# A change to a kernel

A Trainium2 kernel in raw Bass. Each change is traced through the code before it is run; then its result is given, and at the end why.

## The inputs

From the reference program:

~~~python
D_MODEL = 1024
BATCH = 1
SEQ = 512
DEPTH = 2
RET_HEADS = 4
RET_DK = 128
RET_DV = 128
FOX_HEADS = 8
FOX_DH = 64
D_FF = 2816
CHUNK = 128
Q_BLOCK = 128
ROPE_BASE = 10000.0
EPS = 1e-6
RET_QK = RET_HEADS * RET_DK
RET_V = RET_HEADS * RET_DV
FOX_W = FOX_HEADS * FOX_DH
IN_SPLITS = (RET_QK, RET_QK, RET_V, RET_V, FOX_W, FOX_W, FOX_W, FOX_HEADS, D_MODEL, D_MODEL)
IN_COLS = sum(IN_SPLITS)
BLOCK = 128
NORM_EPS = 1e-6
SWA_WINDOW = 128
SWA_HEADS = 4
SWA_KV_HEADS = 2
SWA_HEAD_DIM = 64
CONV_WIDTH = 256
CONV_K = 3
MLA_HEADS = 4
MLA_Q_RANK = 256
MLA_KV_RANK = 128
MLA_NOPE_DIM = 64
MLA_ROPE_DIM = 32
MLA_V_DIM = 64
ROPE_THETA = 10000.0
SB_HEADS = 4
SB_HEAD_DIM = 64
GROUP_WIDTH = 256
N_GROUPS = 4
D_MIX = GROUP_WIDTH * N_GROUPS
A_Q = SWA_HEADS * SWA_HEAD_DIM
A_KV = SWA_KV_HEADS * SWA_HEAD_DIM
SB_W = SB_HEADS * SB_HEAD_DIM
D_IN = int(sum(IN_SIZES))
SPLIT_IDX = [int(v) for v in np.cumsum(IN_SIZES)[:-1]]
_drawn_inputs = setup_inputs
def setup_inputs(seed=0):
    out = dict(first_inputs(seed))
    for name, value in second_inputs(seed + 1).items():
        if name != "x":
            out[name + "_2"] = value
    return out
def setup_inputs(seed=0):
    import zlib
    import numpy as np
    out = dict(_drawn_inputs(seed))
    spreads = {}
    factors = {'ret_norm': 3.362,
     'norm_ffn2': 2.733,
     'attn_sinks_2': 8.0,
     'conv_b_2': 8.0,
     'mla_q_norm_2': 5.922,
     'mla_kv_norm_2': 3.596}
    for name, (base, spread) in spreads.items():
        noise = np.random.default_rng([zlib.crc32(name.encode()), seed]).standard_normal(out[name].shape)
        drawn = base * np.exp(spread * noise) if base else spread * noise
        out[name] = __import__('jax').numpy.asarray(drawn.astype(out[name].dtype))
    for name, factor in factors.items():
        out[name] = (out[name] * factor).astype(out[name].dtype)
    return out
~~~

## The kernel

This version passes the check below. Parts that the changes do not touch are left out, as marked.

~~~python
from contextlib import ExitStack
import numpy as np
import concourse.bass as bass
import concourse.mybir as mybir
F32 = mybir.dt.float32
F32R = mybir.dt.float32r
I32 = mybir.dt.int32
BF16 = mybir.dt.bfloat16
ALU = mybir.AluOpType
ACT = mybir.ActivationFunctionType
AX_X = mybir.AxisListType.X
P = 128
D, S, DEPTH, F = 1024, 512, 2, 2816
KD = D // P
TT = S // P
# ... lines 16 to 76 left out
C_ID, C_ONE, C_NONE, C_NTRI, C_KEEP = 0, 128, 256, 384, 512
# ... lines 78 to 98 left out
class Steps:
    def __init__(self, sem, *names, started=0):
        self.sem, self.names, self.n, self.started = sem, names, len(names), started
    def at(self, round_, name):
        return self.sem, round_ * self.n + (self.names.index(name) + 1 + self.started)
    def before(self, round_):
        return self.sem, round_ * self.n + self.started
def build(nc, stream, x_in, vec, const, mask, decay, rope, ff_w, pos, rows, out):
    ctx = ExitStack()
    with ctx:
# ... lines 109 to 112 left out
        def sem(name):
            return ctx.enter_context(nc.semaphore(name))
        bank = [ctx.enter_context(nc.psum_tensor(f"bank{i}", [P, S], F32)) for i in range(8)]
# ... lines 116 to 120 left out
        spread_low = sb("spread_low", [P, S], F32R, spread_mem)
        gap("spread", S * 4, spread_mem)
        spread_high = sb("spread_high", [P, S], F32R, spread_mem)
# ... lines 124 to 126 left out
        diag = sb("diag", [P, S])
# ... lines 128 to 146 left out
        ident, ones = cst[:, C_ID:C_ID + P], cst[:, C_ONE:C_ONE + P]
# ... lines 148 to 207 left out
        m1, sw = diag, ssq
# ... lines 209 to 255 left out
        cxs = diag
# ... lines 257 to 313 left out
        ginv = sb("ginv", [P, 4, TT], F32, out_mem)
# ... lines 315 to 348 left out
        chain = Steps(sem("chain_dve"), "RC", "H", "L", "DH", "DG", "RB")
# ... lines 350 to 353 left out
        ffs = Steps(sem("forget_dve"), "H", "L", "Z", "ZB", "LF", "C", "CH", "CL0", "CL1")
# ... lines 355 to 358 left out
        ret_sc, ret_pv, ret_tr = (Steps(sem(f"ret_{k}_pe"), "P") for k in ("scores", "values", "turned"))
        ret = Steps(sem("ret_dve"), "Q", "QC", "QS", "QR", "K", "KC", "KS", "KR", "G0", "P0", "P1", "P2", "P3", "G1")
        ret_end = Steps(ret.sem, "Q", "QC", "QS", "QR", "K", "KC", "KS", "KR", "P0", "P1", "P2", "P3", "G0", "G1")
        ret_n = Steps(sem("ret_norm_dve"), "RC", "N0", "N1", "N2", "N3")
# ... lines 363 to 367 left out
        fx_s = [Steps(sem(f"fox_scores_{e}_pe"), "P") for e in "ab"]
        fx_v = Steps(sem("fox_values_pe"), "P")
        fx_t = [Steps(sem(f"fox_turned_{e}_pe"), "T0", "T1", "T2") for e in "ab"]
        fx_q = Steps(sem("fox_qk_dve"), "Q", "K")
        fx_p = Steps(sem("fox_rest_dve"), "QA", "QB", "CA", "CB", "KA", "KB")
        fx_r = Steps(sem("fox_qk_act"), "QA", "QB", "RA", "RB", "KA", "GA", "KB", "GB")
        fx_m = [Steps(sem(f"fox_max_{e}_dve"), "M", "N") for e in "ab"]
        fx_n = [Steps(sem(f"fox_normed_{e}_dve"), "R1", "R0", "N") for e in "ab"]
        fx_o = [Steps(sem(f"fox_turned_{e}_dve"), "E") for e in "ab"]
        fx_l = Steps(sem("fox_out_dve"), "YL")
        fx_x = [Steps(sem(f"fox_exp_{e}_act"), "X1", "X0") for e in "ab"]
        fx_c = [Steps(sem(f"fox_turned_{e}_act"), "E0", "E2") for e in "ab"]
        fx_h = Steps(sem("fox_out_act"), "YH")
        mrg_d = Steps(sem("merge_dve"), "G", "R", "F", "M", "L")
        mrg_a = Steps(sem("merge_act"), "SR", "SF", "MH")
        trig = Steps(sem("trig_dve"), "F", "A", *[f"{w}{i}" for w in "sc" for i in range(7)])
        trig_act = Steps(sem("trig_act"), "SIN0", "SIN1", "COS")
        pj = Steps(sem("proj_dve"), "T0", "T1", "T2", "T3", "Q0", "Q1", "KV", "AK", "A0", "A1", "D0", "D1", "E0", "E1")
        lat_pe = Steps(sem("latent_pe"), "COL", "BC")
        lat = Steps(sem("latent_dve"), "SUM", "I", "H", "L", "QH", "GQ", "KH", "GK", "N0", "N1", "L0", "NK", "L1", "LK")
        lat_act = Steps(sem("latent_act"), "S0", "S1", "SK", "DQ", "DK", "H0", "H1", "HK")
        mla = Steps(sem("mla_q_dve"), "Z", "KC", "KM", "KR", *[f"{w}{h}" for h in range(MH) for w in "CSR"])
        mla_act = Steps(sem("mla_q_act"), "KV", "KW", *[f"{w}{h}" for h in range(MH) for w in "PVW"])
        key_pe = Steps(sem("mla_turned_pe"), "T")
        nope_pe = Steps(sem("mla_keys_pe"), "N")
        kv = Steps(sem("mla_kv_dve"), "V0", "V1")
        kv_act = Steps(sem("mla_kv_act"), "C1", "C2", "C3", "N0", "N1", "N2", "N3")
        conv = Steps(sem("conv_dve"), "C", "X", "U", "A", "B", "D", "G", "Y")
        mla_sc = Steps(sem("mla_scores_pe"), "SC")
        mla_mx = Steps(sem("mla_max_dve"), "M", "N")
        mla_ex = Steps(sem("mla_exp_act"), "X")
        mla_pe = Steps(sem("mla_turned_probs_pe"), "T0", "T1", "T2")
        mla_v = Steps(sem("mla_values_pe"), "V", "B")
        mla_y = Steps(sem("mla_values_act"), "Y")
        mla_o = Steps(sem("mla_out_dve"), "O0", "O1")
        mla_dve = Steps(sem("mla_values_dve"), "E", "R")
        mla_ev = Steps(sem("mla_turned_probs_act"), "E0", "E2")
        swa_hi = Steps(sem("swa_operands_act"), "K", "Q0", "Q1")
        swa_lo = Steps(sem("swa_operands_dve"), "K", "Q0", "Q1")
        stick_hi = Steps(sem("stick_operands_act"), "Q0", "K0", "Q1", "K1")
        stick_lo = Steps(sem("stick_operands_dve"), "Q0", "K0", "Q1", "K1")
        swa_sc = Steps(sem("swa_scores_pe"), "SC")
        swa_mx = Steps(sem("swa_max_dve"), "M", "S", "N")
        swa_ex = Steps(sem("swa_exp_act"), "X", "K")
        swa_pe = Steps(sem("swa_turned_probs_pe"), "T0", "T1")
        swa_v = Steps(sem("swa_values_pe"), "V", "B")
        swa_y = Steps(sem("swa_values_act"), "Y")
        swa_o = Steps(sem("swa_out_dve"), "O0", "O1")
        swa_dve = Steps(sem("swa_values_dve"), "E", "Q", "R")
        swa_ev = Steps(sem("swa_turned_probs_act"), "E0")
        sb_sc = Steps(sem("stick_scores_pe"), "Z")
        sb_ln = Steps(sem("stick_log_act"), "AB", "EX", "LN")
        sb_keep = Steps(sem("stick_log_dve"), "S0", "S1", "K0", "S2", "K1", "K2")
        sb_hi = Steps(sem("stick_rounded_act"), "H0", "H1", "H2")
        sb_lo = Steps(sem("stick_rest_dve"), "LS0", "L0", "L1", "L2", "LS")
        sb_pe = Steps(sem("stick_values_pe"), "A", "V")
# ... lines 424 to 430 stand in the diff
        gate_y = Steps(sem("gated_dve"), "Y")
        gate_h = Steps(sem("gated_hi_act"), "H")
        gate_l = Steps(sem("gated_lo_dve"), "L")
        sqrt_set = sem("sqrt_set_act")
        x_tr = Steps(sem("x_turned_pe"), "T")
        x_tok = Steps(sem("x_turned_act"), "E")
        rows_in = sem("rows_in")
        out_pe = Steps(sem("out_pe"), "T0", "T1", "T2")
        out_sq = Steps(sem("out_squares_act"), "H", "Q0", "Q1", "Q2", "Q3")
        out_sd = Steps(sem("out_std_act"), "SD")
        out_rest = Steps(sem("out_rest_dve"), "B")
        post = Steps(sem("post_dve"), "RC", "Z0", "Z1", "X")
        next_sq = Steps(sem("next_act"), "Q", "SD")
        next_h = Steps(sem("next_dve"), "RC", "H")
        next_tr = Steps(sem("next_turned_pe"), "T")
        next_hi = Steps(sem("next_hi_act"), "A", "B")
        next_lo = Steps(sem("next_lo_dve"), "A", "B")
        HEAD_AT = ((2, 0), (3, 0), (2, 128), (4, 0))
        FOX_AT = ((3, 256), (3, 0), (2, 0), (4, 0))
        HALVES = (slice(0, FDH), slice(FDH, P))
        FOX_KEYS = ((6, (0, 1, 3, 6)), (7, (2, 4, 7, 9)), (5, (5, 8)))
        KEYS_AT = (0, 512, 1024, 896)
        VALUES = (1, 2)
        HEAD_OUT = 2 * P
        KEY_ROWS = slice(64, 64 + KR_W)
        FIRST_BLOCK = (0, 1, 3, 6)
        STICK_AT = (0, 512, 1024, 896)
        SWA_BANKS = (2, 3)
        STICK = ((0, 0), (1, 0), (2, 0), (1, 384))
        STICK_BANKS = ((2, 3, 4), (1, 5, 0))
        PIECES = ((0, 0, 512), (1, 512, 512), (2, 1024, 256))
        FILL_BANK = (0, 1, 0, 1, 0, 1, 0, 1, 7, 7, 7, 7, 7, 6)
        CONV_TILES = 3 * (CONV_W // P)
        GROUP_BANKS = ((4, 5), (0, 1), (2, 3))
        OUT_BANKS = ((4, 5, 6, 7), (0, 1, 2, 3))
        X_TURNED = ((0, 1, 2), (3, 4, 5), (6, None, 7))
        OFF = (0, 512, 896, 1152)
        FIRST_BANKS = ((4, 5), (4, 0))
        def rest_done(d):
            rest = KF - KT_MAJOR
            return range(d * rest // UNITS, (d + 1) * rest // UNITS)
        block = ctx.enter_context(nc.Block())
        @block.sync
        def _(sp):
            sp.dma_start(raw[:, 0, :], stream[0]).then_inc(raw_in[0], 16)
            sp.dma_start(vecs[:], vec).then_inc(vec_in, 16)
            sp.dma_start(raw[:, 1, :], stream[1]).then_inc(raw_in[1], 16)
            for i in range(X_PARTS // 2, X_PARTS):
                d = slice(i * KD // X_PARTS, (i + 1) * KD // X_PARTS)
                sp.dma_start(x[:, d, :], x_in[:, d, :]).then_inc(x_part[i], 16)
            sp.dma_start(cst[:], const).then_inc(const_in, 16)
            sp.dma_start(mask32[:], mask).then_inc(mask_in, 16)
            sp.dma_start(posi[:], pos).then_inc(pos_in, 16)
            with sp.Fori(1, N_PANELS // RAW_SLOTS) as g:
                for n in range(RAW_SLOTS):
                    sp.wait_ge(split_lo, g * RAW_SLOTS + (n + 1 - RAW_SLOTS))
# ... lines 487 to 496 left out
        def _(pe):
# ... lines 498 to 513 left out
            def chain_col(n, b):
                pe.wait_ge(*acc.at(n * KD + KD - 1, "ACC"))
                for t in range(TT):
                    last = pe.matmul(bank[b][:, t:t + 1], ssq[:, t * P:(t + 1) * P], ones[:, 0:1],
                                     start=True, stop=True)
                last.then_inc(chain_col_pe.sem, 1)
            def spread(o, high, low):
                pe.matmul(o[:], minus[:, 0:P], high, start=True, stop=False)
                return pe.matmul(o[:], minus[:, 0:P], low, start=False, stop=True)
            def chain_bc(n, b):
                pe.wait_ge(*chain.at(n, "DG"))
                spread(bank[b], spread_high[:], spread_low[:]).then_inc(chain_bc_pe.sem, 1)
# ... lines 526 to 604 left out
            def ret_turn(it):
                pe.wait_ge(*ret_n.at(it, "N3"))
                for t in range(TT):
                    last = pe.transpose(bank[5][:, t * P:(t + 1) * P], yn[:, t * P:(t + 1) * P], ident)
# ... lines 609 to 656 left out
            def fox_transposes(it, e):
                pe.wait_ge(*fx_n[e].at(it, "N"))
                for b, blocks in FOX_KEYS:
                    for j, blk in enumerate(blocks):
                        last = pe.transpose(bank[b][:, j * P:(j + 1) * P], fp[:, e, blk * P:(blk + 1) * P], ident)
# ... lines 662 to 711 left out
            def transposes(p_, sem_):
                for b, blocks in ((6, (6, 7, 8, 9)), (7, (0, 3, 4, 5)), (5, (1, 2))):
                    for j, blk in enumerate(blocks):
                        last = pe.transpose(bank[b][:, j * P:(j + 1) * P], p_[:, blk * P:(blk + 1) * P], ident)
# ... lines 716 to 742 left out
            def mix_out(l, n, idx):
                for d in range(KD):
# ... lines 745 to 747 left out
                    for k in range(KD):
                        if d == 0:
                            pe.wait_ge(*mrg_d.at(l * KD + k, "L"))
# ... lines 751 to 774 left out
            def back(o, values, copied, pair):
                pe.wait_ge(*copied.at(pair, "Y"))
                for t in range(TT):
                    last = pe.transpose(o[:, t * P:(t + 1) * P], yv[:, t * P:(t + 1) * P], ident)
# ... lines 779 to 802 left out
            def swa_turn(m, h):
                for b, blocks in ((6, (4, 5, 6, 7)), (7, (1, 2, 3))):
                    for j, blk in enumerate(blocks):
                        last = pe.transpose(bank[b][:, j * P:(j + 1) * P], pr[:, h % 2, blk * P:(blk + 1) * P], ident)
# ... lines 807 to 829 left out
            def stick_after(m, h):
                it = m * BH + h
                for i in range(TT):
# ... lines 833 to 836 left out
                    for j in range(i, TT) if i else (0, 1, 3, 2):
                        if i == 0 and j < TT - 1:
                            pe.wait_ge(*sb_lo.at(it, f"L{j}"))
# ... lines 840 to 857 left out
            def bank_free(m, c):
                it = m * 2
                gate0 = m * KD
                free = (pj.at(m, "E0"), pj.at(m, "E1"), conv.at(it, "C"), conv.at(it, "X"), conv.at(it, "G"),
                        conv.at(it + 1, "C"), conv.at(it + 1, "X"), conv.at(it + 1, "G"),
# ... lines 863 to 868 left out
            def hybrid(m):
                q0 = At(0, SECOND + m * LAYER2)
                def turn_x(batch):
# ... lines 872 to 878 left out
                    for i in range(KD // 2):
                        last = pe.transpose(bank[4][:, i * P:(i + 1) * P],
                                            x[:, c * (KD // 2) + i, t * P:(t + 1) * P], ident)
                    last.then_inc(x_tr.sem, 1)
                def sums(p):
# ... lines 884 to 887 left out
                    for i, src in enumerate((ssq[:], x2[:, 0, :])):
                        for t in range(TT):
                            c = i * TT + t
                            last = pe.matmul(bank[0][:, c:c + 1], src[:, t * P:(t + 1) * P], ones[:, 0:1],
# ... lines 892 to 904 left out
                for t in range(TT):
                    last = pe.transpose(bank[7][0:KEY_ROWS.stop, t * P:(t + 1) * P],
                                        vtm[:, t, TM_COLS - KEY_ROWS.stop:TM_COLS], ident)
# ... lines 908 to 911 left out
                pe.wait_ge(*lat.at(m, "SUM"))
                pe.wait_ge(*lat_act.at(m, "SK"))
                for i, src in enumerate((qsq[:, 0, :], ksq[:])):
                    for t in range(TT):
                        c = i * TT + t
                        last = pe.matmul(bank[4][:, c:c + 1], src[:, t * P:(t + 1) * P], ones[:, 0:1],
# ... lines 918 to 922 left out
                spread(bank[5], diag_q[:], low_q[:])
                spread(bank[6], diag_k[:], low_k[:]).then_inc(lat_pe.sem, 1)
# ... lines 925 to 1001 left out
                    turn_x(batches[1])
                    if h % 2:
                        swa_values(m, h // 2)
                    turn_x(batches[2])
                for h in range(BH):
                    it = m * BH + h
                    if h == 0:
                        fill(m, MH + SWH)
                        back(bank[6], swa_v, swa_y, m * 2 + 1)
                        pe.wait_ge(*gate_in.at(m * KD + 1, "G"))
                        stick_scores(m, 1)
                    stick_after(m, h)
                    if h < BH - 1:
                        fill(m, MH + SWH + 1 + h)
                    else:
                        pe.wait_ge(*gn.at(m, "SUM"))
                        pe.wait_ge(*sb_dve.at(m * BH + 2, "T"))
                        for t in range(TT):
                            last = pe.matmul(bank[4][:, t:t + 1], cgs[:, t * P:(t + 1) * P], ones[:, 0:1],
                                             start=True, stop=True)
                        last.then_inc(gn_pe.sem, 1)
                        fill(m, 12)
                    if h < BH - 2:
                        pe.wait_ge(*sb_dve.at(it, "T"))
                        stick_scores(m, h + 2)
                    pe.wait_ge(*(sb_act.at(it - 1, "O") if h else swa_o.at(m * 2 + 1, "O1")))
                    stick_values(m, h)
                def turn(y, i):
                    pe.wait_ge(*gn.at(m, f"N{i}"))
                    for c in range(2):
                        for t in range(TT):
                            last = pe.transpose(bank[GROUP_BANKS[i][c]][:, t * P:(t + 1) * P],
                                                y[:, t, c * P:(c + 1) * P], ident)
                    last.then_inc(gn_pe.sem, 1)
                pe.wait_ge(*sb_dve.at(m * BH + BH - 1, "T"))
                pe.wait_ge(*gn.at(m, "C"))
                turn(y_swa, 0)
                turn(y_mla, 1)
                fill(m, 13)
                turn(y_sb, 2)
                def by_token(o, t, k, yh, yl, at, c, first, last):
                    tok = slice(t * P, (t + 1) * P)
                    pe.matmul(o, yh[:, k, tok], wh[:, at.slot, c], start=first, stop=False)
                    pe.matmul(o, yl[:, k, tok], wh[:, at.slot, c], start=False, stop=False)
                    return pe.matmul(o, yh[:, k, tok], wl[:, at.slot, c], start=False, stop=last)
                w0 = q0 + BT_WOUT
                pe.wait_ge(*gate_in.at(m * KD + KD - 1, "G"))
                for j, k in enumerate(READY):
                    at, c = w0 + j // 2, slice(j % 2 * S, (j % 2 + 1) * S)
                    if j % 2 == 0:
                        panel_ready(at)
                    pe.wait_ge(*gate_l.at(m * KD + j, "L"))
                    for t in range(TT):
                        last = by_token(bank[OUT_BANKS[0][t]][:], t, k, ygh, ygl, at, c, j == 0, j == KD - 1)
                    if j % 2 == 1:
                        last.then_inc(panel_done, 1)
# ... lines 1058 to 1064 stand in the diff
                    pe.wait_ge(*next_h.at(t, "H"))
                    for c in range(2):
                        for i in range(KD // 2):
                            d = c * (KD // 2) + i
                            last = pe.transpose(bank[OUT_BANKS[c][t]][:, i * P:(i + 1) * P],
                                                hn[:, t % 2, d * P:(d + 1) * P], ident)
                    last.then_inc(next_tr.sem, 1)
                for group in ((0,), (1,), (2, 3)) if m < DEPTH - 1 else ((0,), (1,), (2,), (3,)):
                    for j, k in enumerate(READY):
                        at, c = w0 + KD // 2 + j // 2, slice(j % 2 * S, (j % 2 + 1) * S)
                        if group == (0,) and j % 2 == 0:
                            panel_ready(at)
                        for t in group:
                            last = by_token(bank[OUT_BANKS[1][t]][:], t, k, ygh, ygl, at, c, j == 0, j == KD - 1)
                            if t < TT - 1 and j == KD - 1:
                                last.then_inc(out_pe.sem, 1)
                        if t == TT - 1 and j % 2 == 1:
                            last.then_inc(panel_done, 1)
                        if m < DEPTH - 1 and t == TT - 1 and j in (1, 5):
                            turn_next(j // 4)
                if m == DEPTH - 1:
                    return
                first, rest = range(KD // 2), range(KD // 2, KD)
                for t, tiles, turned in ((0, first, None), (1, first, None), (0, rest, 2), (1, rest, None),
                                         (2, first, 3), (2, rest, None), (3, first, None), (3, rest, None)):
                    pe.wait_ge(*next_lo.at(t, "AB"[tiles is rest]))
                    for k in tiles:
                        at = q0 + LAYER2 + k // 2
                        panel_ready(at)
                        c = slice(k % 2 * S, k % 2 * S + TM_COLS)
                        last = by_token(bank[4 + t][:, 0:TM_COLS], t, k, xh, xl, at, c, k == 0, k == KD - 1)
                        if t == TT - 1 and k % 2 == 1:
                            last.then_inc(panel_done, 1)
                    if turned:
                        turn_next(turned)
            pe.wait_ge(warm_set, 1)
            for _ in range(5):
                pe.matmul(bank[7][:], rstd[:, 0:P], rstd[:], start=True, stop=True)
            for l in range(DEPTH):
                p0 = At(l * (LAYER1 // SLOTS), 0)
                ffn_in(l * 2, l * 3, p0, FIRST_BANKS[0])
                ffn_out(l * 2, p0 + FFN_IN)
                n = l * 3 + 1
                for t in range(TT):
                    pe.wait_ge(*resid.at(n * KD + t, "X"))
                def chain_steps(p):
                    if p == 0:
                        chain_col(n, 0)
                    elif p == 2:
                        chain_bc(n, 1)
                token_major(p0 + AT_RV, (4, 5, 6, 7), S, lambda k: x_ready(n, k), after_panel=chain_steps)
                pe.wait_ge(*chain.at(n, "RB"))
                token_major(p0 + AT_FV, (0, 1, 2, 3), S)
                pe.wait_ge(*tm.at(l, "RV3"))
                pe.wait_ge(*ffs.at(l, "L"))
                for k in range(KD):
# ... lines 1121 to 1139 left out
        def _(act):
# ... lines 1141 to 1145 left out
            def squares(n, after=None):
                for d in range(KD):
# ... lines 1148 to 1150 left out
                    act.activation((sq, diag)[d % 2][:], x[:, d, :], ACT.Square).then_inc(prep_sq.sem, 1)
# ... lines 1152 to 1219 left out
            def fox_keys(it, e):
                act.wait_ge(*fx_q.at(it, "K"))
                for dst in khl, kgh:
                    act.activation(dst[HALVES[e], e, :], k32[HALVES[e], :], ACT.Copy).then_inc(fx_r.sem, 1)
# ... lines 1224 to 1310 left out
            def stick_logs(m, h):
# ... lines 1312 to 1320 left out
                act.activation(buf, buf, ACT.Ln, bias=ones[:, 0:1]).then_inc(sb_ln.sem, 1)
# ... lines 1322 to 1327 left out
            def hybrid(m):
# ... lines 1329 to 1355 left out
                for i, (name, dst) in enumerate((("N0", cqh[:, 0, :]), ("N1", cqh[:, 1, :]), ("NK", ckh[:]))):
                    act.wait_ge(*lat.at(m, name))
                    act.activation(dst, cn[:, i % 2, :], ACT.Copy).then_inc(lat_act.sem, 1)
# ... lines 1359 to 1382 left out
                def values_copied(values, st, pair):
                    act.wait_ge(*values.at(pair, "V"))
                    act.activation(yv[:], bank[5][:], ACT.Copy).then_inc(st.sem, 1)
                def rounded(st, dst, src):
                    act.activation(dst, src, ACT.Copy).then_inc(st.sem, 1)
# ... lines 1388 to 1422 left out
                for h in range(SWH):
# ... lines 1424 to 1441 left out
                    elif h == 2:
                        act.wait_ge(*conv.at(m * 2 + 1, "Y"))
                        for i, dst in enumerate((cgs, cxs)):
                            act.activation(dst[:], y_conv[:, i, :], ACT.Square).then_inc(gn_act.sem, 1)
# ... lines 1446 to 1475 left out
                act.wait_ge(*gn.at(m, "C"))
# ... lines 1477 to 1573 left out
            for l in range(DEPTH):
# ... lines 1575 to 1585 left out
                for p in range(1, KD):
                    high(p0 + AT_RV + p + LEAD)
                act.wait_ge(*ffs.at(l, "ZB"))
                act.activation(fa[0:FF_W], fz[0:FF_W], ACT.Abs).then_inc(ffs_act.sem, 1)
                act.wait_ge(*ffs_act.at(l, "ABS"))
                act.activation(fa[0:FF_W], fa[0:FF_W], ACT.Exp, scale=-1.0).then_inc(ffs_act.sem, 1)
                act.wait_ge(*ffs_act.at(l, "EXP"))
                act.activation(fa[0:FF_W], fa[0:FF_W], ACT.Ln, bias=ones[0:FF_W, 0:1]).then_inc(ffs_act.sem, 1)
                for h in range(RH):
                    high(p0 + AT_RG + h + LEAD)
                    act.wait_ge(*rg.at(l * RH + h, "T"))
                    act.activation(rgs[:, h, :], tg[:], ACT.Silu).then_inc(rg_act.sem, 1)
                retention(l, p0 + AT_RET)
                forgetting(l, p0 + AT_FOX)
                merge(l, p0 + AT_MERGE)
                squares(l * 3 + 2, lambda d: high(p0 + AT_WOUT + d + LEAD))
                high(p0 + AT_FFN2 + LEAD)
                chain_std(l * 3 + 2, 6)
                ffn_in(l * 2 + 1, p0 + AT_FFN2)
                act.activation(root[:], eps[:], ACT.Sqrt).then_inc(sqrt_set, 1)
                ffn_out(l * 3 + 3, p0 + AT_FFN2 + FFN_IN)
                high(p0 + LAYER1 + LEAD)
                act.wait_ge(sqrt_set, l + 1)
                if l < DEPTH - 1:
                    chain_std(l * 3 + 3, 6)
            for m in range(DEPTH):
                hybrid(m)
        @block.vector
        def _(dve):
            def low(at):
                dve.wait_ge(split_hi, at.done())
                dve.tensor_tensor(wl[:, at.slot, :], raw[:, at.raw, :], wh[:, at.slot, :].bitcast(F32),
                                  ALU.subtract).then_inc(split_lo, 1)
            def prepare(n, d, g):
                gain = gains2[:, d:d + 1] if n == FINAL else vecs[:, g * KD + d:g * KD + d + 1]
                dve.wait_ge(*resid.at(n * KD + d, "X"))
                dve.tensor_scalar(xh[:, d, :], x[:, d, :], gain, None, ALU.mult).then_inc(prep.sem, 1)
                dve.wait_ge(*prep.at(n * KD + d, "XH"))
                dve.scalar_tensor_tensor(out=xl[:, d, :], in0=x[:, d, :], scalar=gain,
                                         in1=xh[:, d, :].bitcast(F32), op0=ALU.mult,
                                         op1=ALU.subtract).then_inc(prep.sem, 1)
            def add_squares(n, d):
                dve.wait_ge(*prep_sq.at(n * KD + d, "SQ"))
                if d == 0:
                    dve.tensor_copy(ssq[:], sq[:]).then_inc(acc.sem, 1)
                else:
                    dve.wait_ge(*acc.at(n * KD + d - 1, "ACC"))
                    dve.tensor_tensor(ssq[:], ssq[:], (sq, diag)[d % 2][:], ALU.add).then_inc(acc.sem, 1)
            def minus_high(col, n, st):
                dve.tensor_scalar(halves[:, 0:n], col, -1.0, None, ALU.mult).then_inc(st.sem, 1)
            def minus_low(col, n, st):
                dve.scalar_tensor_tensor(out=halves[:, 2 * TT:2 * TT + n], in0=col, scalar=-1.0,
                                         in1=halves[:, 0:n].bitcast(F32), op0=ALU.mult, op1=ALU.subtract)\
                   .then_inc(st.sem, 1)
            def diagonal(dst, at, st):
                dve.tensor_tensor(dst.rearrange("p (t c) -> p t c", c=P),
# ... lines 1642 to 1647 stand in the diff
                diagonal(high, 0, st)
                dve.wait_ge(*st.at(n, "L"))
                diagonal(low, 2 * TT, st)
            def norm_chain(n, b, between=None):
                dve.wait_ge(*chain_sd.at(n, "SD"))
                dve.reciprocal(rstd_col, std_col).then_inc(chain.sem, 1)
                dve.wait_ge(*chain.at(n, "RC"))
                minus_high(rstd_col, TT, chain)
                diagonals(spread_high[:], spread_low[:], rstd_col, chain, n)
                if between:
                    between()
                dve.wait_ge(*chain_bc_pe.at(n, "BC"))
                dve.tensor_copy(rstd[:], bank[b][:]).then_inc(chain.sem, 1)
            def scaled(dst, src, st):
                dve.tensor_tensor(dst, src, rstd[:], ALU.mult).then_inc(st.sem, 1)
            def ffn_in(f, n, idx, first_banks):
                def pair(j, a, b, at, first=False, second=True):
                    it = f * KF + j
                    if not first:
                        low(at + LEAD)
                    dve.wait_ge(panel_done, at.done(2))
                    scaled(ta[:], a[:], fin)
                    scaled(tb[:], b[:], fin)
                    dve.wait_ge(*fin_act.at(it, "SILU"))
                    dve.wait_ge(*fin.at(it, "B"))
                    dve.tensor_tensor(u32[:], sa[:], tb[:], ALU.mult).then_inc(fin.sem, 1)
                    if second:
                        low(at + 1 + LEAD)
                    dve.wait_ge(*fin_act.at(it, "UH"))
                    dve.tensor_tensor(ul[:, j, :], u32[:], uh[:, j, :].bitcast(F32), ALU.subtract)\
                       .then_inc(fin.sem, 1)
                late = n == 0
                dve.wait_ge(*chain.at(n, "RB"))
                pair(0, *(bank[i] for i in first_banks), idx, True, not late)
                pair(1, bank[2], bank[3], idx + 2, late)
                with dve.Fori(1, KF // 2) as i:
                    for q in range(2):
                        pair(i * 2 + q, bank[2 * q], bank[2 * q + 1], (idx + 2 * q).fours(i))
            def ffn_out(f, n, idx):
                with dve.Fori(0, KT_MAJOR // SLOTS) as i:
                    for q in range(SLOTS):
                        low((idx + q + LEAD).fours(i))
                rest = KF - KT_MAJOR
                steps = 0
                for d in range(KD):
                    done = (d + 1) * rest
                    if done % UNITS == 0:
                        dve.wait_ge(panel_done, (idx + KT_MAJOR).done(done // UNITS))
                    else:
                        dve.wait_ge(fout.sem, f * (KD - 2) + steps + 1)
                        steps += 1
                    dve.scalar_tensor_tensor(out=x[:, d, :], in0=bank[(4 + d) % 8][:], scalar=0.5,
                                             in1=x[:, d, :], op0=ALU.mult, op1=ALU.add).then_inc(resid.sem, 1)
                    if d == 0 and n == FINAL:
                        dve.wait_ge(gains_set, 1)
                    prepare(n, d, n)
# ... lines 1704 to 1721 left out
            def retention(l, idx):
                def rotated(it, dst, src, name, at):
# ... lines 1724 to 1727 left out
                    dve.tensor_tensor(dst[:], sw[:], rp[:, 1, :], ALU.mult).then_inc(ret.sem, 1)
                    dve.wait_ge(*ret.at(it, name + "S"))
                    dve.tensor_tensor(dst[:], dst[:], m1[:], ALU.add).then_inc(ret.sem, 1)
# ... lines 1731 to 1768 left out
            def fox_loaded(dst, src):
                dve.tensor_tensor(dst, src[:], rstd[:], ALU.mult).then_inc(fx_q.sem, 1)
# ... lines 1771 to 1879 left out
            ROPE_ROWS = slice(64, 112)
# ... lines 1881 to 1885 left out
            def reduced(w, dst, shift, ready):
                a, k, dst = turn[ROPE_ROWS], whole[ROPE_ROWS], dst[ROPE_ROWS]
# ... lines 1888 to 1898 left out
                for i, c in enumerate((c1, c2, c3)):
                    dve.scalar_tensor_tensor(out=dst, in0=k, scalar=-c, in1=src, op0=ALU.mult, op1=ALU.add)\
                       .then_inc(trig.sem, 1)
                    dve.wait_ge(*trig.at(0, w + str(i + 2)))
                    src = dst
                dve.tensor_scalar(dst, dst, shift * full, limit, ALU.add, ALU.min).then_inc(trig.sem, 1)
                dve.wait_ge(*trig.at(0, w + "5"))
                dve.tensor_scalar(dst, dst, -limit, None, ALU.max).then_inc(trig.sem, 1)
# ... lines 1907 to 1928 left out
            def normalised(dst, values, st, pair, o):
                dve.wait_ge(*values.at(pair, "B"))
                for i in range(2):
                    h = pair % 2 * 2 + i
                    dve.tensor_tensor(dst[:, :, h * SDH:(h + 1) * SDH],
                                      o[:].rearrange("p (t c) -> p t c", c=P)[:, :, i * SDH:(i + 1) * SDH],
                                      sinv[:, h, :].rearrange("p (t c) -> p t c", c=1).to_broadcast([P, TT, SDH]),
                                      ALU.mult).then_inc(st.sem, 1)
            def stick_log_sums(m, h):
# ... lines 1938 to 1964 left out
                for i, (b, c, n) in enumerate(PIECES):
                    dve.wait_ge(*sb_hi.at(it, f"H{i}"))
# ... lines 1967 to 1970 left out
            def hybrid(m):
# ... lines 1972 to 1976 left out
                def normed(dst, src, st):
                    if m == 0:
                        scaled(dst, src, st)
                    else:
                        dve.tensor_copy(dst, src).then_inc(st.sem, 1)
# ... lines 1982 to 2007 left out
                for i, (dst, b) in enumerate(((cq[:, 0, :], 2), (cq[:, 1, :], 3), (ckv[:], 0))):
                    dve.wait_ge(panel_done, (q0 + BT_CQ + i).done())
                    normed(dst, bank[b][:], pj)
# ... lines 2011 to 2022 left out
                minus_high(both, 2 * TT, lat)
                dve.wait_ge(*lat.at(m, "H"))
                minus_low(both, 2 * TT, lat)
                diagonal(diag_q[:], 0, lat)
                dve.wait_ge(*lat.at(m, "L"))
# ... lines 2028 to 2116 left out
                def rest(st, hi, name, dst, src, rounded):
                    dve.wait_ge(*hi.at(m, name))
                    dve.tensor_tensor(dst, src, rounded.bitcast(F32), ALU.subtract).then_inc(st.sem, 1)
# ... lines 2120 to 2143 left out
                    elif h == 2:
                        rest(swa_lo, swa_hi, "Q1", aql[:, 1, :], aq[:, 1, :], aqh[:, 1, :])
                    elif h == MH - 1:
                        stick_rests(0)
                for h in range(SWH):
                    it = m * SWH + h
                    if h == 0:
                        dve.wait_ge(*mla_dve.at(m * MH + MH - 1, "R"))
                        normalised(y_mla, mla_v, mla_o, m * 2 + 1, bank[FILL_BANK[MH + h + 1]])
                    elif h == 2:
                        dve.wait_ge(*swa_dve.at(it - 1, "R"))
                        normalised(y_swa, swa_v, swa_o, m * 2, bank[FILL_BANK[MH + h + 1]])
                    dve.wait_ge(*swa_pe.at(it, "T1"))
                    dve.wait_ge(*(swa_v.at(m * 2, "V") if h >= 2 else mla_v.at(m * 2 + 1, "V")))
                    dve.tensor_copy(prt[:, h % 2, P:4 * P], bank[7][:, 0:3 * P]).then_inc(swa_dve.sem, 1)
                    dve.wait_ge(*swa_ex.at(it, "K"))
                    dve.tensor_tensor(ssum[:, h % 2, :], ssum[:, h % 2, :], esk[:, h % 2, :], ALU.add)\
                       .then_inc(swa_dve.sem, 1)
                    dve.wait_ge(*swa_dve.at(it, "Q"))
                    dve.reciprocal(sinv[:, h, :], ssum[:, h % 2, :]).then_inc(swa_dve.sem, 1)
                    if h < SWH - 1:
                        swa_max(m, h + 1)
                    if MH + h < CONV_TILES:
                        conv_step(MH + h)
                    else:
                        gate_load(MH + h - CONV_TILES)
                    if h == 1:
                        stick_rests(1)
                    if h == SWH - 1:
                        dve.wait_ge(*gn_act.at(m, "Q1"))
                        dve.tensor_tensor(cgs[:], cgs[:], cxs[:], ALU.add).then_inc(gn.sem, 1)
                dve.wait_ge(*swa_v.at(m * 2 + 1, "V"))
                stick_log_sums(m, 0)
                gate_load(2)
                dve.wait_ge(*swa_dve.at(m * SWH + SWH - 1, "R"))
                normalised(y_swa, swa_v, swa_o, m * 2 + 1, bank[6])
                for h in range(BH):
                    dve.wait_ge(*sb_pe.at(m * BH + h, "A"))
                    dve.wait_ge(*sb_lo.at(m * BH + h, "LS"))
                    for b, c, n_ in PIECES:
                        last = dve.tensor_tensor(lsg[:, h % 2, c:c + n_], lsg[:, h % 2, c:c + n_],
                                                 bank[STICK_BANKS[h % 2][b]][:, 0:n_], ALU.add)
                    last.then_inc(sb_dve.sem, 1)
                    if h < BH - 1:
                        stick_log_sums(m, h + 1)
                        gate_load(3 + h)
                dve.wait_ge(*gn_act.at(m, "D0"))
                dve.reciprocal(ginv[:, 0:2, :], gstd[:, 0:2, :]).then_inc(gn.sem, 1)
                dve.wait_ge(*gn_pe.at(m, "COL"))
                dve.tensor_copy(gsum[:, 3, :], bank[4][:, 0:TT]).then_inc(gn.sem, 1)
                def group_scaled(y, i):
                    dve.tensor_tensor(y[:], y[:], ginv[:, i, :].rearrange("p (t c) -> p t c", c=1)
                                      .to_broadcast([P, TT, GROUP]), ALU.mult).then_inc(gn.sem, 1)
                dve.wait_ge(*gn.at(m, "I0"))
                group_scaled(y_swa, 0)
                group_scaled(y_mla, 1)
                gate_load(KD - 2)
# ... lines 2201 to 2209 stand in the diff
                        dve.wait_ge(*gate_l.at(it - 2, "L"))
                    if d // 2 == 1:
                        if d == 2:
                            dve.wait_ge(*gn_pe.at(m, "BC"))
                            for c in range(2):
                                dve.scalar_tensor_tensor(out=y_conv[:, c, :], in0=y_conv[:, c, :],
                                                         scalar=vecs[:, bass.ds(m * KD + (V_GRP + 2 + c), 1)],
                                                         in1=bank[0][:], op0=ALU.mult, op1=ALU.mult)\
                                   .then_inc(gn.sem, 1)
                        dve.wait_ge(*gn.at(m, f"B{d - 2}"))
                        dve.tensor_tensor(yg[:, j % 2, :], y_conv[:, d - 2, :], gates[:, d, :], ALU.mult)\
                           .then_inc(gate_y.sem, 1)
                    else:
                        i = (0, None, 1, 2)[d // 2]
                        dve.wait_ge(*gate_s.at(m * KD + d, "S"))
                        dve.wait_ge(*gn_pe.at(m, f"T{i}"))
                        dve.scalar_tensor_tensor(out=yg[:, j % 2, :], in0=bank[GROUP_BANKS[i][d % 2]][:],
                                                 scalar=vecs[:, bass.ds(m * KD + (V_GRP + d), 1)], in1=gates[:, d, :],
                                                 op0=ALU.mult, op1=ALU.mult).then_inc(gate_y.sem, 1)
                def gated_lo(j):
                    dve.wait_ge(*gate_h.at(m * KD + j, "H"))
                    dve.tensor_tensor(ygl[:, READY[j], :], yg[:, j % 2, :], ygh[:, READY[j], :].bitcast(F32),
                                      ALU.subtract).then_inc(gate_l.sem, 1)
                gated(0)
                gated(1)
                for j in range(2, KD):
                    gated_lo(j - 2)
                    if j == 2:
                        gate_load(KD - 1)
                    gated(j)
                    if j in (2, 3):
                        ahead(BT_GATE + KD - 4 + j)
                gated_lo(KD - 2)
                gated_lo(KD - 1)
                ahead(BT_WOUT, KD // 2 + 1)
                dve.wait_ge(*out_sq.at(m, "H"))
                dve.tensor_scalar(zrest[:], zsum[:, 0, :], 1.0 / D, EPS, ALU.mult, ALU.add).then_inc(out_rest.sem, 1)
                dve.wait_ge(rows_in, (3 if m else 2) * 16)
                def residual(t):
                    it = m * TT + t
                    dve.wait_ge(*out_sd.at(it, "SD"))
                    dve.reciprocal(zinv[:, t:t + 1], zstd[:, t:t + 1]).then_inc(post.sem, 1)
                    dve.wait_ge(*post.at(it, "RC"))
                    if m < DEPTH - 1 and t >= 2:
                        dve.wait_ge(*next_tr.at(t - 2, "T"))
                    for c in range(2):
                        dve.scalar_tensor_tensor(out=hn[:, t % 2, c * S:(c + 1) * S], in0=bank[OUT_BANKS[c][t]][:],
                                                 scalar=zinv[:, t:t + 1], in1=g_post[:, c * S:(c + 1) * S],
                                                 op0=ALU.mult, op1=ALU.mult).then_inc(post.sem, 1)
                        if it == DEPTH * TT - 1:
                            dve.wait_ge(*post.at(it, f"Z{c}"))
                            dve.tensor_tensor(x[:, 2 * t + c, :], x[:, 2 * t + c, :], hn[:, t % 2, c * S:(c + 1) * S],
                                              ALU.add).then_inc((half_tile, post.sem)[c], 1)
                    if it == DEPTH * TT - 1:
                        return
                    dve.wait_ge(*post.at(it, "Z1"))
# ... lines 2266 to 2330 left out
            dve.tensor_copy(ident16[:], ident).then_inc(mask_set, 1)
            for l in range(DEPTH):
# ... lines 2333 to 2345 left out
                dve.wait_ge(*ffs.at(l, "H"))
# ... lines 2347 to 2349 left out
                for dst, at, banks in ((v_ret, AT_RV, (4, 5, 6, 7)), (v_fox, AT_FV, (0, 1, 2, 3))):
                    dve.wait_ge(panel_done, (p0 + at).done(KD // 2))
                    for t in range(TT):
                        dve.tensor_scalar(dst[:, t, :], bank[banks[t]][:], rstd_col[:, t:t + 1], None, ALU.mult)\
# ... lines 2354 to 2362 left out
                for h in range(RH):
# ... lines 2364 to 2367 left out
                    if h == 0:
# ... lines 2369 to 2372 left out
                        dve.tensor_tensor_scan(cum[0:FF_W, :], ones[0:FF_W, 0:1].to_broadcast([FF_W, S]), fz[0:FF_W], 0.0,
                                               ALU.mult, ALU.add).then_inc(ffs.sem, 1)
                        dve.wait_ge(*ffs.at(l, "C"))
# ... lines 2376 to 2408 left out
            def both_norms(between):
# ... lines 2410 to 2420 left out
                minus_high(rstd_col, TT, chain)
                diagonals(spread_high[:], spread_low[:], rstd_col, chain, FINAL)
# ... lines 2423 to 2494 left out
def second_layer(a, l):
# ... lines 2496 to 2500 left out
    def spread(rope):
        gap = np.zeros((*rope.shape[:-1], half), np.float32)
        return np.concatenate([rope[..., :half], gap, rope[..., half:]], -1)
    tokens = np.concatenate([a_v, d_v, spread(c_kr), np.zeros((D, S - TM_COLS), np.float32)], 1)
    uq = a["mla_w_uq_2"][l].reshape(2, P, MH, M_NOPE + M_ROPE)
    uq = np.concatenate([uq[..., :M_NOPE], spread(uq[..., M_NOPE:]), np.zeros((2, P, MH, P - MLA_K), np.float32)], -1)
# ... lines 2507 to 2558 left out
~~~

## The check

Each version is built for the chip and then run in the instruction-level simulator with its race detector on. The run must end, and the outputs must be finite and agree with the reference within bounds. A version can fail by a data race, a semaphore race, a deadlock, NaN or inf, wrong values, a read of memory that it has not written, or a refusal by the build. The simulator fills memory that was never written with NaN and refuses most reads of bytes that still belong to an earlier tile.

## Change 1, to the kernel above

~~~diff
--- before.py
+++ after.py
@@ -424,7 +424,7 @@
         sb_dve = Steps(sem("stick_values_dve"), "T")
         sb_act = Steps(sem("stick_values_act"), "P", "O")
         gn_pe = Steps(sem("group_pe"), "COL", "T0", "T1", "T2", "BC")
-        gn = Steps(sem("group_dve"), "SUM", "I0", "C", "N0", "N1", "I1", "H", "N2", "L", "DH", "DG", "B0", "B1")
+        gn = Steps(sem("group_dve"), "SUM", "I0", "C", "N0", "N1", "I1", "N2", "DG", "B0", "B1")
         gn_act = Steps(sem("group_act"), "S1", "Q0", "Q1", "S0", "D0", "S2", "D1")
         gate_in = Steps(sem("gate_in_dve"), "G")
         gate_s = Steps(sem("gate_silu_act"), "S")
@@ -1058,7 +1058,7 @@
                     if j == 1:
                         pe.wait_ge(*gn.at(m, "DG"))
                         pe.wait_ge(*gate_y.at(m * KD + 2, "Y"))
-                        spread(bank[0], spread_high[:], spread_low[:]).then_inc(gn_pe.sem, 1)
+                        pe.matmul(bank[0][:], ones, diag[:], start=True, stop=True).then_inc(gn_pe.sem, 1)
                 pe.wait_ge(*gn.at(m, "B1"))
                 pe.wait_ge(*gate_y.at(m * KD + 5, "Y"))
                 def turn_next(t):
@@ -1642,6 +1642,11 @@
                                   ident.rearrange("p (t c) -> p t c", t=1).to_broadcast([P, TT, P]),
                                   halves[:, at:at + TT].bitcast(F32).rearrange("p (t c) -> p t c", c=1)
                                   .to_broadcast([P, TT, P]), ALU.mult).then_inc(st.sem, 1)
+            def plain_diagonal(dst, col, st):
+                dve.tensor_tensor(dst[:].rearrange("p (t c) -> p t c", c=P),
+                                  ident.rearrange("p (t c) -> p t c", t=1).to_broadcast([P, TT, P]),
+                                  col.rearrange("p (t c) -> p t c", c=1).to_broadcast([P, TT, P]),
+                                  ALU.mult).then_inc(st.sem, 1)
             def diagonals(high, low, col, st, n):
                 dve.wait_ge(*st.at(n, "H"))
                 minus_low(col, TT, st)
@@ -2201,9 +2206,8 @@
                 dve.wait_ge(*gn_act.at(m, "D1"))
                 dve.reciprocal(ginv[:, 2:4, :], gstd[:, 2:4, :]).then_inc(gn.sem, 1)
                 dve.wait_ge(*gn.at(m, "I1"))
-                minus_high(ginv[:, 3, :], TT, gn)
                 group_scaled(y_sb, 2)
-                diagonals(spread_high[:], spread_low[:], ginv[:, 3, :], gn, m)
+                plain_diagonal(diag, ginv[:, 3, :], gn)
                 def gated(j):
                     d, it = READY[j], m * KD + j
                     if j >= 2:
~~~

### Trace

1. The diff by hunk.
 - `gn` loses "H", "L", "DH", going from 13 names to 10; this touches semaphore `group_dve`.
 - On PE, the `spread` pair of matmuls into `bank[0]` becomes one `pe.matmul(bank[0][:], ones, diag[:], start=True, stop=True)`, with the same `gn_pe` increment.
 - A new helper `plain_diagonal` writes a [P, 512] diagonal from `ident` and a [P, TT] column.
 - On DVE, `minus_high` and `diagonals` go; `group_scaled(y_sb, 2)` stays, followed by `plain_diagonal(diag, ginv[:, 3, :], gn)`.

2. Do the increments match the ten names? DVE order per round: the `cgs` add (SUM, 1), reciprocal of `ginv[:, 0:2]` (I0, 2), copy to `gsum` (C, 3), `group_scaled` twice (N0 4, N1 5), reciprocal of `ginv[:, 2:4]` (I1, 6), `group_scaled(y_sb, 2)` (N2, 7), `plain_diagonal` (DG, 8), and two `y_conv` products (B0 9, B1 10). In round 1, `at` adds 10, so DG is 18 and B1 is 20, and the increments land there. The printed waits use SUM, C, I0, I1, N0–N2, DG, B0, B1, all still present. The generic `H` and `L` waits inside `diagonals` apply to `chain`, which keeps them.

3. Waits removed with `diagonals`: `st.at(n, "H")` and `st.at(n, "L")`. They guarded `halves`, which this path no longer reads. Does the new read of `ginv[:, 3, :]` have its own guard? `dve.wait_ge(*gn.at(m, "I1"))` stands before both remaining instructions, and I1 is the reciprocal that writes columns 2 and 3. The same-engine read-after-write is therefore covered by a semaphore, one of the remedies that the Trainium skill's VectorE page names.

4. Is `diag` free when DVE writes it? Its alias `cxs` is written by ACT as Square (Q1) and read in the SUM add. DVE waited on Q1 before SUM. The wait for `gn` at 6 includes the SUM increment, so that read has finished. ACT squares S0 and S2 come before D1 in `gn_act`, and DVE waits for D1 before this section. The earlier holder `m1` belongs to `retention` in the first stage.

5. Is the PE read ordered after the write? The line `pe.wait_ge(*gn.at(m, "DG"))` remains, and DG is now carried by `plain_diagonal` itself. At m = 0 the wait is 8, which only the eighth increment reaches.

6. Who overwrites `diag` after the PE read? In round 1, ACT squares into `cxs` after `conv.at(m * 2 + 1, "Y")`. DVE issues that convolution after it waited for `gn_pe.at(0, "BC")` in `gated`, and BC fires on completion of the new matmul. That chain closes the write-after-read. The ACT output squares are in left-out lines; their destinations are not assumed.

7. Are the values the same? Before: halves held the negated column in high and low parts, and `minus` restored the sign. Now diag[p, t*128+c] = ident[p, c] * ginv[p, 3, t]. The product with a matrix of ones sums over p, so out[i, t*128+c] = ginv[c, 3, t]. The sign is positive on both paths. The contents of `cst` are built in left-out lines, but `ones` is `cst[:, C_ONE:C_ONE + P]`, 128 columns, with C_NONE starting at 256. Plain fp32 needs no high/low split.

8. Operand legality: `ones` shares `cst` with `ident`, which DVE reads without a bitcast, and `diag` is added to `ssq` without one; `ssq` against `ones[:, 0:1]` is already an accepted matmul. Stationary is [128, 128], moving is [128, 512], and output is 512 fp32, one bank, the limit in the Trainium skill's PSUM page. The warm-up `pe.matmul(bank[7][:], rstd[:, 0:P], rstd[:]...)` has that shape. `start=True, stop=True` suffices for a one-matmul group. Both DVE inputs begin at partition 0.

9. Bank 0: `turn(y_mla, 1)` filled banks 0 and 1, and the reader's guard `gate_y.at(m * KD + 2, "Y")` still stands before the matmul. The DVE read of bank 0 waits for BC. Neither order moved.

10. `spread_high`, `spread_low` and `halves` go unwritten here. Does anyone read them later in this stage expecting these values? The latent path refills `halves` with `minus_high(both, ...)` and uses `diag_q` and `diag_k`. The only printed reader of these values was the replaced `spread` call.

11. Weighing: no fault emerges. The riskiest new access is the reuse of `diag` between ACT squares, DVE and PE; the I1 and D1 waits close it before the write, and `gn_pe` BC closes it after. The version is expected to pass, with left-out users of `diag` as the residual doubt.

Verdict before the run: it passes the check (chance of passing: 90 in 100).

### Result

The version passed the check. It also gave the right result on a Trainium2 chip.

## Why change 1 passed

A near version deadlocked:

~~~text
DeadlockException: Deadlock detected!
simulate(): machine quiescent with 13 timeline(s) still parked — deadlock:
  Core 0: DVE waits for PE, PE waits for DVE.
  The program has branches, so an instruction said to be still to come may never run.
  Core 0: DVE is stuck at I-15426 (TensorScalarPtr, kernel.py:2219): group_pe (Sem218) is 4 and must be >= 5. PE I-7828 (Matmult, kernel.py:1061) would add 1, but comes 1 instruction after I-7827, where PE is stuck; 5 more instructions would add to it.
  Core 0: PE is stuck at I-7827 (EventSemaphore, just before kernel.py:1061): group_dve (Sem219) is 8 and must be >= 11. DVE I-15426 (TensorScalarPtr, kernel
~~~

From that version to this one:

~~~diff
--- before.py
+++ after.py
@@ -425,5 +425,5 @@
         sb_act = Steps(sem("stick_values_act"), "P", "O")
         gn_pe = Steps(sem("group_pe"), "COL", "T0", "T1", "T2", "BC")
-        gn = Steps(sem("group_dve"), "SUM", "I0", "C", "N0", "N1", "I1", "H", "N2", "L", "DH", "DG", "B0", "B1")
+        gn = Steps(sem("group_dve"), "SUM", "I0", "C", "N0", "N1", "I1", "N2", "DG", "B0", "B1")
         gn_act = Steps(sem("group_act"), "S1", "Q0", "Q1", "S0", "D0", "S2", "D1")
         gate_in = Steps(sem("gate_in_dve"), "G")
~~~

The change removes three DVE increments of `group_dve` per round: those of `minus_high`, `minus_low` and one of the two `diagonal` calls. `Steps.at` turns a name into a count by its position in the list, so the list must shrink with the instructions. It does: "SUM", "I0", "C", "N0", "N1", "I1", "N2", "DG", "B0", "B1" match ten increments in issue order, and `plain_diagonal` is the eighth. `pe.wait_ge(*gn.at(m, "DG"))` therefore asks for 8 in the first round.

The near version differs only in that list, which still held thirteen names with "DG" eleventh. Its message says PE is stuck because `group_dve` "is 8 and must be >= 11". DVE had made its eight increments and stood at the `y_conv` product, waiting for `group_pe` 5, which is "BC". PE would add that with the matmul just after its wait, so each waited on the other. The rule comes from the code and the message.

For the data, `dve.wait_ge(*gn.at(m, "I1"))` precedes the read of `ginv`, and the DG wait precedes the PE read of `diag`. The sum over partitions of `ident` times the column gives the broadcast with positive sign.

The trace in hindsight. The forecast was right. Step 2 decided it: ten increments against ten names, DG at 8 and 18, B1 at 20; the recount agrees. Steps 3 and 5 close the read of `ginv` and the DG wait. Step 6 rested partly on left-out lines: `conv_step`, the place where DVE issues the second round's convolution, and the output squares. Step 7 took the contents of `ones` from its name, and step 10 could only name printed readers of `spread_high`. The pass settles these doubts for the simulator run, and the chip run gave the right result as well.

To carry over. When a change removes or adds instructions that increment a semaphore whose wait values come from positions in a name list, recount the list against the increments in issue order and recompute each wait, in the first and a later round.
